# A change to a kernel

A Trainium2 kernel in Tile. Each change is traced through the code before it is run; then its result is given, and at the end why.

## The reference

~~~python
import numpy as np
def setup_inputs():
    m, k, n = 4096, 4096, 4096
    return {
        "a": np.random.randn(m, k).astype(np.float32),
        "b": np.random.randn(k, n).astype(np.float32),
        "bias": np.random.randn(n).astype(np.float32),
    }
def reference(a: np.ndarray, b: np.ndarray, bias: np.ndarray) -> np.ndarray:
    return np.tanh(np.matmul(a, b) + bias)
import numpy as _np_drawn
_drawn = setup_inputs
def setup_inputs():
    _np_drawn.random.seed(43460892)
    return _drawn()
~~~

## The kernel

This version passes the check below. Parts that the changes do not touch are left out, as marked.

~~~python
import heapq
from bisect import bisect_left, insort
from contextlib import ExitStack
import concourse.bass as bass
import concourse.tile as tile
from concourse import mybir
from concourse._compat import with_exitstack
from concourse.bass import ds
P = 128
QP = 32
NB = 512
NH = NB // 2
NCW = 2 * NB
T = 16
TB = 4
TP = T // 2
G = 2
WARM = 11
fp32 = mybir.dt.float32
fp16 = mybir.dt.float16
ADD = mybir.AluOpType.add
SUB = mybir.AluOpType.subtract
TANH = mybir.ActivationFunctionType.Tanh
PLACES = 51
UNITS = {"big": 4, "out": 2, "half": 1}
TWO = 1
KEPT = ((), ("s1", "a22", "s4"), ("a11", "a12", "s3", "s2", "s1", "a22", "s4"), ())
# ... lines 28 to 38 stand in the diff
    (0, 1, 2, 2, 2, 2, 2, 2),
    (0, 3, 3, 3, 3, 3, 3, 3),
)
BASIS = ("a11", "a12", "a22", "s2")
STORED = BASIS + ("s1", "s3", "s4")
Q_ORDER = (0, 2, 1, 3)
class Buf:
    def __init__(self, name, shape, dtype=fp16, cls="big", atoms=1):
        self.name, self.shape, self.dtype, self.cls = name, shape, dtype, cls
        self.atoms = range(atoms)
        self.writer, self.readers = {}, {}
        self.users = 0
        self.place = self.tile = None
        self.due = None
    def __getitem__(self, key):
        return self.tile[key]
class Place:
    def __init__(self, whole, at, units, over=None):
        self.whole, self.at, self.units, self.over = whole, at, units, over
        self.box = over.box if over and over.units < 4 else {}
        self.mate = None
class Places:
# ... lines 61 to 72 left out
    def give(self, place):
# ... lines 74 to 77 left out
        else:
            line.append(place)
class Bank:
    def __init__(self, index):
        self.index = index
        self.atoms = range(2)
        self.writer, self.readers = {}, {}
        self.pe, self.rest = None, set()
        self.make = self.tile = None
    def __getitem__(self, key):
        if self.tile is None:
            self.tile = self.make(self.index)
# ... lines 90 to 96 stand in the diff
    LATE = 0.1
    FAR = 50.0
    def __init__(self):
        self.ops = []
        self.bufs = []
        self.last_pe = None
    def buf(self, *args, **kw):
        buf = Buf(*args, **kw)
        self.bufs.append(buf)
        return buf
    def add(self, eng, dur, emit, reads=(), writes=(), nbytes=0, hw=True, soft=None, early=0.0, lead=0.0, reach=1e9, after=None, rate=None):
# ... lines 108 to 113 stand in the diff
        for group, writing in ((reads, False), (writes, True)):
            for access in group:
                buf, atoms = access if isinstance(access, tuple) else (access, access.atoms)
                if isinstance(buf, Bank):
                    if eng == "PE":
                        preds |= buf.rest
                        buf.rest = set()
                        buf.pe = op
                        buf.writer, buf.readers = {}, {}
                        continue
                    if buf.pe:
                        preds.add(buf.pe)
# ... lines 126 to 139 left out
        op.bufs = [b for b in seen if b.cls]
# ... lines 141 to 146 left out
        op.preds = preds
        op.succs = []
# ... lines 149 to 154 left out
    def rank(self):
# ... lines 156 to 159 left out
        for op in self.ops:
            if op.soft is not None:
                after = max((p.due + p.dur + self.lag_between(p, op) for p in op.preds), default=op.due)
# ... lines 163 to 166 left out
    def schedule(self):
# ... lines 168 to 170 left out
        for i, b in enumerate(self.bufs):
            if b.users:
                b.order = (b.due, i)
                insort(queue[b.cls], b.order)
        ready = {e: [] for e in ("PE", "DVE", "ACT", "POOL", "SP")}
        busy = dict.fromkeys(ready, 0.0)
        pipes = ([], [])
        clock = [0.0, 0]
        events = [(0.0, -1, 0)]
        for op in self.ops:
            op.left = len(op.preds)
            op.ready = 0.0
# ... lines 183 to 188 stand in the diff
            near = (at_pe[0] + (op.early or 1e9), 0)
            for b in want:
                until = min(b.order, near)
                e4, e2, e1 = (bisect_left(queue[cls], until) for cls in UNITS)
                w, h, q = places.room()
                same = sum(x.cls == b.cls for x in want) - 1
                q2 = max(0, (e1 - q + 1) // 2)
                if b.cls == "big":
                    e2 = min(e2, max(0, SMALL - small[0]))
                    ok = w > max(same, e4 + max(0, (e2 + q2 - h + 1) // 2))
                elif b.cls == "out":
# ... lines 200 to 224 left out
        while events:
            now = events[0][0]
            while events and events[0][0] <= now + 1e-9:
                _, n, kind = heapq.heappop(events)
# ... lines 229 to 231 left out
                elif kind == 4:
                    op = self.ops[n]
                    flow(now)
                    pipes[op.hw].append([op.lag - 2.0, op])
                    next_flow(now)
                elif kind == 1:
                    op = self.ops[n]
                    done += 1
                    for b in op.bufs:
                        b.users -= 1
                        if not b.users:
# ... lines 243 to 248 stand in the diff
                                heapq.heappush(events, (now, s.n, 2))
                elif kind == 2:
                    op = self.ops[n]
                    insort(ready[op.eng], (op.due, op.n))
            for eng, waiting in ready.items():
                if busy[eng] > now + 1e-9:
# ... lines 255 to 260 stand in the diff
                    for b in op.bufs:
                        if b.place is None:
                            b.place = places.take(UNITS[b.cls])
                            small[0] += b.cls == "out"
                            queue[b.cls].remove(b.order)
                    op.start = now
                    if eng == "PE":
                        at_pe[0] = op.due
                    end = now + op.dur
# ... lines 270 to 275 stand in the diff
                    heapq.heappush(events, (op.done, n, 1))
                    for s in op.succs:
                        s.ready = max(s.ready, end if s.eng == eng else op.done)
                        s.left -= 1
                        if not s.left:
                            heapq.heappush(events, (s.ready, s.n, 2))
                    break
        assert done == len(self.ops), (done, len(self.ops))
        return sorted(self.ops, key=lambda op: (op.start, op.n))
# ... lines 285 to 292 left out
):
    nc = tc.nc
    M, K = a.shape
# ... lines 296 to 298 left out
    NP = M // (2 * P)
    KQ = K // 4
    singles = ctx.enter_context(tc.tile_pool(name="singles", bufs=1))
    places = ctx.enter_context(tc.tile_pool(name="places", bufs=1))
    psum = ctx.enter_context(tc.tile_pool(name="psum", bufs=1, space=bass.MemoryType.PSUM))
    dram = ctx.enter_context(tc.tile_pool(name="dram", bufs=1, space=bass.MemoryType.DRAM))
    ctx.enter_context(tc.manual_schedule())
    plan = Plan()
    add, new = plan.add, plan.buf
    def fixed(name, shape, dtype):
        buf = Buf(name, shape, dtype, cls=None)
        buf.tile = singles.tile(shape, dtype, name=name)
        return buf
    def bank_tile(i):
        return psum.tile([P, NB], fp32, name=f"ps_{i}", tag=f"ps_{i}")
# ... lines 314 to 329 stand in the diff
        buf.tile = dram.tile([P, 2, NB], fp32, name=f"state_{i}")
        states.append(buf)
    zeros = fixed("zeros", [P, NB], fp16)
    ident = fixed("ident", [P, P], fp16)
    LO, HI = ds(0, NH), ds(NH, NH)
    HALF = (LO, HI)
    def dve(n, emit, reads, writes, wide=False, **kw):
        add("DVE", 0.15 + n / (960 if wide else 1900), emit, reads, writes, **kw)
    def act(n, emit, reads, writes, **kw):
        add("ACT", 0.17 + n / 1200, emit, reads, writes, **kw)
    def tt(o, x, y, op, n, reads, writes, wide=True, **kw):
        dve(n, lambda: nc.vector.tensor_tensor(out=o(), in0=x(), in1=y(), op=op), reads, writes, wide, **kw)
    def copy(o, x, n, reads, writes, **kw):
        act(n, lambda: nc.scalar.copy(o(), x()), reads, writes, **kw)
    def at(buf, *key):
        key = key if len(key) > 1 else key[0] if key else slice(None)
        return lambda: buf[key]
    ALL = slice(None)
# ... lines 348 to 358 left out
    def transpose(dst, src, h=1, t0=0):
# ... lines 360 to 370 left out
    def load_rows(tl, srcs, nbytes, rate=325e3):
        def emit():
            for q in Q_ORDER:
                src, key = srcs(q)
                nc.gpsimd.dma_start(out=tl[(ds(q * QP, QP), *key)], in_=src)
        add("POOL", 4 * 0.55, emit, (), (tl,), nbytes=nbytes, hw=False, rate=rate)
    def natural(pair, kept, own=False):
        s = {}
        for name in ("a11", "a22", "a21", "a12"):
            r, h = int(name[1]) - 1, int(name[2]) - 1
            tl = new("nat", [P, 4, T * QP])
            s[name] = new(name, [P, T, P], atoms=2)
            def srcs(q, r=r, h=h):
                src = a[ds((2 * pair + r) * P, P), ds(q * KQ + h * T * QP, T * QP)]
                return src.rearrange("(mb p) k -> p mb k", p=QP), ()
            load_rows(tl, srcs, P * T * P * 4)
            for u in range(2):
                def emit(dst=s[name], tl=tl, u=u, h=h):
                    transpose(dst[ALL, ALL, ds(u * 2 * QP, 2 * QP)], tl[ALL, ds(2 * u, 2), ALL], h)
                add("DVE", turn_time(1024, h), emit, (tl,), ((s[name], (u,)),))
        if own:
            asum(s, "s3", "a11", "a21", SUB)
        asum(s, "s1", "a21", "a22", ADD)
        asum(s, "s2", "s1", "a11", SUB)
        if not own:
            asum(s, "s3", "a11", "a21", SUB, over="a21")
# ... lines 397 to 424 stand in the diff
        s[name] = s[over] if over else new(name, [P, T, P], atoms=2)
        tt(at(s[name]), at(x), at(y), op, T * P, (x, y), (s[name],), wide=False)
# ... lines 427 to 444 stand in the diff
        if isinstance(pq[0][name], Skew):
            x, y = pq[0][name].x, pq[0][name].y
            v = new("v" + name, [P, TP, P], cls="out")
            z = new("z" + name, [P, T, P], atoms=2)
# ... lines 449 to 459 stand in the diff
        for o, i, x, k, w, l, op in (
            (y, 0, q, lo, q, hi, ADD), (y, 1, y, lo, p, lo, SUB),
            (z, 0, p, lo, q, lo, SUB), (z, 1, p, hi, y, hi, SUB),
        ):
            tt(
                at(o, ALL, (lo, hi)[i]), at(x, ALL, k), at(w, ALL, l), op, TP * P,
                [(v, (0,) if v is y and k is lo and v is x else (1,)) if v is y else v for v in (x, w)],
                ((o, (i,)),), wide=False,
# ... lines 468 to 477 stand in the diff
        }
    class Block:
        def __init__(self, bufs, j=None):
            self.bufs, self.j = bufs, j
            self.n = TB // len(bufs)
        def part(self, i, of, half=None):
            nt = TB // of
            buf, t0 = self.bufs[i * nt // self.n], i * nt % self.n
            cols = ALL if half is None else (LO, HI)[half]
            js = (0, 1) if half is None else (half,)
            if self.j is None:
                return buf, (ALL, ds(t0, nt), cols), [2 * t + h for t in range(t0, t0 + nt) for h in js]
# ... lines 490 to 492 left out
        def parts(self, half=None):
            return [self.part(i, len(self.bufs), half) for i in range(len(self.bufs))]
        def deps(self, half=None):
            return [(buf, atoms) for buf, _, atoms in self.parts(half)]
        def tile(self, t, half=None):
            buf, key, _ = self.part(t, TB, half)
            return buf[key][:, 0]
    def block(name):
        return Block([new(name, [P, TB, NB], atoms=2 * TB)])
    def load_b(buf, c, k0, nt, j=None, t0=0, early=0.0):
        dx, dt = (1, QP) if k0 >= TB else (TB, 1)
        n, first = (2 * NB, c * NCW) if j is None else (NB, c * NCW + j * NB)
        k1 = k0 - k0 % TB
        off = b.offset + (k1 * QP + (k0 - k1) * dt) * N + first
        one = nt == 1
# ... lines 508 to 514 stand in the diff
                dst = buf[ds(q * QP, QP)]
# ... lines 516 to 522 stand in the diff
        bop[name, blk] = block(name)
        load_b(bop[name, blk].bufs[0], c, (int(name[1]) - 1) * T + blk * TB, TB, int(name[2]) - 1, early=early)
    def subtract(o, x, y, half=(None,) * 3, early=0.0):
        of = max(len(v.bufs) for v in (o, x, y))
        for i in range(of):
            (ob, ok, oa), (xb, xk, xa), (yb, yk, ya) = (v.part(i, of, h) for v, h in zip((o, x, y), half))
            n = TB // of * (NB if half[0] is None else NH)
            tt(
                at(ob, *ok), at(xb, *xk), at(yb, *yk), SUB, n,
                ((xb, xa), (yb, ya)), ((ob, oa),), wide=False, early=early,
            )
    def bsum(bop, name, blk, early=0.0):
        x, y = {"t1": ("b12", "b11"), "t2": ("b22", "t1"), "t3": ("b22", "b12"), "t4": ("b21", "t2")}[name]
        x, y = bop[x, blk], bop[y, blk]
        bop[name, blk] = bop["b12", blk] if name == "t3" else block(name)
        subtract(bop[name, blk], x, y, early=early)
    def bsums(bop, blk, early=0.0):
        for name in ("t1", "t2", "t3", "t4"):
            bsum(bop, name, blk, early)
    class Quarter:
        def __init__(self, block=None, half=0, buf=None, i=0):
            self.block, self.half, self.buf, self.i = block, half, buf, i
            self.bufs = block.bufs if block else [buf]
        def part(self, i, of, _=None):
# ... lines 547 to 550 left out
        def deps(self):
            return self.block.deps(self.half) if self.block else [(self.buf, (self.i,))]
        def tile(self, t):
            return self.block.tile(t, self.half) if self.block else self.buf[ALL, self.i * TB + t, ALL]
    def fine_right(bop, name, keep_raw=False, early=0.0):
        fine = {}
        tiles = [new(f"{k}{name}", [P, TP, NH], atoms=2) for k in ("f1", "f2", "f4", "f3")[:3 + keep_raw]]
        for i in range(2):
            (q11, q12), (q21, q22) = ([Quarter(bop[name, r + i], h) for h in range(2)] for r in (0, 2))
            f1, f2, f4 = (Quarter(buf=tl, i=i) for tl in tiles[:3])
            f3 = Quarter(buf=tiles[3], i=i) if keep_raw else q12
            for o, x, y in ((f1, q12, q11), (f2, q22, f1), (f3, q22, q12), (f4, q21, f2)):
                subtract(o, x, y, (0, 0, 0), early)
            for p, v in {"p1": q11, "p2": q21, "p3": q22, "p7": f3, "p5": f1, "p6": f2, "p4": f4}.items():
                fine[p, i] = v
        return fine
    def product(bank, left, right, t0, nt, start=False):
        for k in range(t0, t0 + nt, TB):
            rb = right[k // TB]
            def emit(k=k, rb=rb):
                for t in range(TB):
                    nc.tensor.matmul(
                        bank[ALL], left[ALL, k + t, ALL], rb.tile(t),
                        start=start and k == t0 and t == 0, stop=k + t == t0 + nt - 1,
                        skip_group_check=True,
                    )
            add("PE", TB * 0.2158, emit, ((left, left.atoms), *rb.deps()), (bank,))
    def fine_product(bank, half, left, right, p):
        buf, at_ = left[p]
        for i in range(2):
            rb = right[p, i]
            def emit(i=i, rb=rb):
                for t in range(TB):
                    nc.tensor.matmul(
                        bank[ALL, HALF[half]], buf[ALL, at_ * TP + i * TB + t, ALL], rb.tile(t),
                        start=False, stop=i == 1 and t == TB - 1, skip_group_check=True,
                    )
# ... lines 588 to 600 left out
        to = {}
# ... lines 602 to 615 left out
        o, w, buf, atom = place("d")
# ... lines 617 to 623 left out
        oy, wy, _, _ = place("y")
        tt(oy, at(be, ALL, LO), at(u), ADD, NH, ((be, (0,)), u), (wy,))
        oz, wz, _, _ = place("z")
        tt(oz, at(al, ALL, HI), at(s), ADD, NH, ((al, (1,)), s), (wz,))
        oo, wo, _, _ = place("o")
# ... lines 629 to 639 left out
    def load_bias(c):
        k = {}
        k["b1"] = new("bias", [P, 2, NB], fp32, atoms=2)
        src = bias[ds(c * NCW, NCW)]
        add(
            "SP", 0.34,
            lambda: nc.sync.dma_start(
                out=k["b1"][ALL].rearrange("P a b -> P (a b)"),
                in_=bass.AP(tensor=src.tensor, offset=src.offset, ap=[[0, P], *src.ap]),
            ),
            (), (k["b1"],), nbytes=P * NCW * 4,
        )
        return k
    def finish_bias(k):
        b1 = k["b1"]
        tt(at(b1, ALL, 1), at(b1, ALL, 1), at(b1, ALL, 0), SUB, NB, ((b1, (0, 1)),), ((b1, (1,)),))
        k["e"] = e = new("edge", [P, 2, NB], fp32, atoms=2)
        for i in range(2):
            tt(at(e, ALL, i, LO), at(b1, ALL, i, HI), at(b1, ALL, i, LO), SUB, NH, ((b1, (i,)),), ((e, (i,)),))
            dve(NH, lambda i=i: nc.vector.memset(e[ALL, i, HI], 0.0), (), ((e, (i,)),))
# ... lines 660 to 665 left out
    def work(duo, name, s, part=None, last=True):
        d, c, k, bop, pair = duo, duo.c, duo.k, duo.bop, duo.pairs[s]
        left, right, bank = {
            "P1": ("a11", "b11", D), "P2": ("a12", "b21", D), "P7": ("s3", "t3", I), "P6": ("s2", "t2", Z),
            "P5": ("s1", "t1", C), "P3": ("s4", "b22", C), "P4": ("a22", "t4", Z),
        }[name]
        bank = bank[s]
# ... lines 673 to 678 left out
        t0, nt = (0, T) if part is None or name == "P3" else (part * TP, TP)
        start = name == "P1" or (name == "P7" and part != 1)
        product(bank, a_[left], [bop.get((right, i)) for i in range(4)], t0, nt, start)
        b1 = k["b1"]
# ... lines 683 to 752 left out
    def run_duo(d, before):
        d.p7, d.p5, d.u, d.wait = [None] * 2, [None] * 2, [None] * 2, [False] * 2
# ... lines 755 to 797 left out
        d.p5 = [None] * 2
        d.p5 = fine(d.a, d.bop, d.right["P5"], "P5", "s1", edge(d.k, 1), lambda: p6_early(d, 0))
        finish_p6(d, 0)
        work(d, "P2", 0)
        d.p7 = fine(d.a, d.bop, d.right["P7"], "P7", "s3", None, lambda: work(d, "P6", 1))
# ... lines 803 to 809 left out
    class Fine:
        def __init__(self, pq, name, right, duo, kept, const=None):
            self.left, self.right = fine_left(pq, name, duo, kept), right
            self.al, self.be = self.here = next_banks()
            self.pre, self.edge, self.deps = const or (at(zeros, ALL, LO), None, (zeros,))
        def run(self, bank, half, p):
            fine_product(bank, half, self.left, self.right, p)
        def first(self):
            al, be = self.al, self.be
            copy(at(be, ALL, LO), self.pre, NH, self.deps, ((be, (0,)),))
            self.run(be, 0, "p1")
            copy(at(al, ALL, LO), at(be, ALL, LO), NH, ((be, (0,)),), ((al, (0,)),))
        def second(self):
            al, be = self.al, self.be
            self.u = new("u", [P, NH], fp32, "half")
            self.run(al, 0, "p2")
            self.run(be, 0, "p6")
            if self.edge:
                tt(at(al, ALL, HI), at(be, ALL, LO), self.edge, ADD, NH, ((be, (0,)), *self.deps), ((al, (1,)),))
            else:
                copy(at(al, ALL, HI), at(be, ALL, LO), NH, ((be, (0,)),), ((al, (1,)),))
            copy(at(self.u), at(be, ALL, LO), NH, ((be, (0,)),), (self.u,))
        def third(self):
            al, be, u = self.al, self.be, self.u
            self.run(be, 0, "p7")
            tt(at(u), at(be, ALL, LO), at(u), SUB, NH, ((be, (0,)), u), (u,))
            self.run(al, 1, "p5")
            tt(at(be, ALL, HI), at(al, ALL, HI), at(u), ADD, NH, ((al, (1,)), u), ((be, (1,)),))
        def fourth(self):
            self.run(self.be, 0, "p4")
            self.run(self.al, 1, "p3")
    class Plain:
        def __init__(self, pq, name, right, pre=None, here=None):
            self.left, self.right, self.pre = [s[name] for s in pq], right, pre
            self.fresh = not pre and not here
            self.here = here or next_banks()
        def run(self, s, part):
            bank = self.here[s]
            if self.pre and not part:
                src, dep = self.pre(s)
                copy(at(bank), src, NB, dep, (bank,))
            product(bank, self.left[s], self.right, part * TP, TP, self.fresh and not part)
        def first(self):
            self.run(0, 0)
        def second(self):
            self.run(0, 1)
        def third(self):
            self.run(1, 0)
        def fourth(self):
            self.run(1, 1)
    ring, kept_banks = [0, 1, 2, 3], []
    def next_banks():
        i = next(i for i in ring if i not in kept_banks)
        ring.remove(i)
        ring.append(i)
        return banks[2 * i], banks[2 * i + 1]
    def finish_in(tl, s, row, col):
        act(NB, lambda: nc.scalar.activation(tl[ALL, s], tl[ALL, s], TANH), ((tl, (s,)),), ((tl, (s,)),), soft=2.0)
        add(
            "SP", 0.34,
            lambda: nc.sync.dma_start(out=out[ds(row * P, P), ds(col, NB)], in_=tl[ALL, s]),
            ((tl, (s,)),), (), nbytes=P * NB * 4, soft=1.0,
        )
# ... lines 873 to 889 stand in the diff
            tl = new("nat", [P, 2, 2 * T * QP])
            def srcs(q, u=u):
                src = a[ds((2 * pair + r) * P + u * 2 * QP, 2 * QP), ds(q * KQ, KQ)]
                return src.rearrange("(mb p) k -> p mb k", p=QP), ()
            load_rows(tl, srcs, P * T * P * 4, 362e3)
            for h, dst in enumerate(pq):
                def emit(dst=dst, tl=tl, u=u, h=h):
                    transpose(dst[ALL, ALL, ds(u * 2 * QP, 2 * QP)], tl[ALL, ALL, ds(h * T * QP, T * QP)], h)
                add("DVE", turn_time(1024, h), emit, (tl,), ((dst, (u,)),), soft=SOFT)
    def fetch_fine(pq, name, pairs, fine):
        duo = min(pairs) // 2
        if fine and (name, duo) in skewed:
            pq[0][name] = pq[1][name] = Skew(name, duo)
            return
        for s, p in zip(pq, pairs):
            s.update(fetch((name,), p))
    def uppers(c, i, pairs):
        if not set(pairs) <= stored:
            return [upper(p) for p in pairs]
        pq = [{}, {}]
        fetch_fine(pq, "a11", pairs, True)
        fetch_fine(pq, "a12", pairs, i < SECONDS[c])
        return pq
    def lowers(c, pairs, fine):
        if not set(pairs) <= whole:
# ... lines 915 to 920 stand in the diff
        if pair in stored:
            return fetch(("a11", "a12"), pair)
        s = {}
        natural_rows(pair, 0, s)
        keep(pair, s, ("a11", "a12"))
        return s
    def others(c, pair, fine):
        if pair in whole:
            return fetch(("s3", "s2", "s1", "a22", "s4"), pair)
        if pair in stored:
            s = fetch(("a22", "s2", "a11", "a12"), pair)
# ... lines 932 to 942 left out
        if c < NC - 1 and (pair in SUMS or c > 1):
            spare = [name for p, name in (("P7", "s3"), ("P5", "s1"), ("P3", "s4")) if p in fine and name in KEPT[c]]
# ... lines 945 to 948 left out
    def step(one, after):
        one.first()
        if waiting:
            waiting.pop()(one.second)
        else:
            one.second()
        def rest(between):
            one.third()
            between()
            one.fourth()
            for s, bank in enumerate(one.here):
# ... lines 960 to 971 stand in the diff
                    Fine(pq, "a12", rights["P2"], min(pairs) // 2, "a12" in KEPT[c]),
                    lambda s, bank: finish_two(bank, st, s, 2 * pairs[s], c * NCW),
                )
                return
            kept_banks.remove(here[0].index // 2)
            ring.remove(here[0].index // 2)
            ring.append(here[0].index // 2)
            one = Plain(pq, "a12", [bop["b21", i] for i in range(4)], here=here)
            step(one, lambda s, bank: finish(bank, 2 * pairs[s], c * NCW))
        for i, pairs in enumerate(duos):
            pq = held if i == 0 and held else uppers(c, i, pairs)
            duo = min(pairs) // 2
            one = Fine(pq, "a11", rights["P1"], duo, "a11" in KEPT[c], ramp(k, 0))
# ... lines 985 to 1003 stand in the diff
            return lambda s: (at(tl, ALL, s), ((tl, (s,)),))
        for i, pairs in enumerate(duos):
            duo = min(pairs) // 2
            if i:
                st = new("st", [P, 2, NB], fp32, atoms=2)
                add(
                    "SP", 0.34,
                    lambda st=st, duo=duo: nc.sync.dma_start(out=st[ALL], in_=states[duo][ALL]),
                    (states[duo],), (st,), nbytes=P * NCW * 4, reach=REACH,
                )
            p7 = new("p7", [P, 2, NB], fp32, atoms=2)
            cs = new("cs", [P, 2, NB], fp32, atoms=2)
            fine = ("P6", "P7", "P5", "P4", "P3")[5 - RISE[c][i]:]
            pq = lowers(c, pairs, fine)
            def make(name, pq, src, right, const=None, start=None, fine=fine, duo=duo):
                if name in fine:
                    return Fine(pq, src, rights[name], duo, src in KEPT[c], const)
                return Plain(pq, src, [bop[right, i] for i in range(4)], start)
            def after_seven(s, bank, p7=p7):
                copy(at(p7, ALL, s), at(bank), NB, (bank,), ((p7, (s,)),))
            def after_six(s, bank, st=st, fine=fine):
# ... lines 1025 to 1033 left out
            def after_four(s, bank, st=st, pairs=pairs, fine=fine):
                if "P4" in fine:
                    finish_sum(bank, st, s, 2 * pairs[s] + 1, c * NCW)
                else:
                    finish(bank, 2 * pairs[s] + 1, c * NCW)
            def after_three(s, bank, cs=cs, pairs=pairs, fine=fine):
                if "P3" in fine:
                    finish_sum(bank, cs, s, 2 * pairs[s], c * NCW + NB)
                else:
                    finish(bank, 2 * pairs[s], c * NCW + NB)
            for p in ("P7", "P6", "P5", "P4", "P3"):
                if p in fine and p not in rights:
# ... lines 1046 to 1052 stand in the diff
    bop, aq, spill = {}, {}, {}
    nobank = {}
    rows4 = [(m, j) for m in range(4) for j in range(2)]
    swapped = [(m, j) for m in (1, 0, 3, 2) for j in range(2)]
    H1 = (2, 0, 1, 3)
    g0, g1 = range(4), range(4, 8)
    def mb(m, j):
        return banks[2 * (m % 4) + j]
    for m in range(8):
        for h in range(2):
            aq[m, h] = new(f"o{m}{h}", [P, T, P], atoms=4)
# ... lines 1064 to 1070 left out
    first = new("first", [P, 4, 4, TB * QP], atoms=4)
    for m in g0:
        src = a[ds(m * P, P), :].rearrange("p (q k) -> p q k", q=4)[:, :, ds(0, TB * QP)]
# ... lines 1074 to 1077 left out
    add(
        "POOL", 0.5,
        lambda: nc.gpsimd.affine_select(
            out=ident[ALL], in_=ident[ALL], compare_op=mybir.AluOpType.is_equal, fill=0.0,
            base=0, pattern=[[-1, P]], channel_multiplier=1,
        ),
        (ident,), (ident,), lead=5.0,
    )
    def both_columns(h, blk):
        bufs = [new(f"b{h + 1}", [P, 2, 2, NB], atoms=TB * 2) for _ in range(2)]
# ... lines 1088 to 1102 stand in the diff
        def srcs(q):
            src = a[ds(m * P, nrow * P), ds(q * KQ + h * T * QP + t0 * QP, nk * QP)]
            return src.rearrange("(mb p) k -> p mb k", p=QP), ()
        load_rows(tl, srcs, nrow * P * nk * P * 4, {TB: 194e3, TP: 265e3, T: 325e3}[nk])
        for r in range(nrow):
            def emit(r=r):
                transpose(aq[m + r, h][ALL, ds(t0, nk), ALL], tl[ALL, ds(4 * r, 4), ALL], h, t0)
            add(
                "DVE", turn_time(P * nk, h, t0), emit, (tl,),
                ((aq[m + r, h], range(t0 // TB, (t0 + nk) // TB)),),
# ... lines 1113 to 1125 left out
    def mms(todo):
        reads, writes, steps = {}, [], []
        for m, j, kt, start, stop in todo:
# ... lines 1129 to 1132 left out
            buf, _, atoms = rb.part(tb, TB)
# ... lines 1134 to 1136 left out
        def emit():
            for bank, left, t, rb, tb, start, stop in steps:
                nc.tensor.matmul(
                    bank[ALL], left[ALL, t, ALL], rb.tile(tb),
                    start=start, stop=stop, skip_group_check=True,
                )
# ... lines 1143 to 1153 left out
        copy(at(spill[m], ALL, j), at(mb(m, j)), NB, (mb(m, j),), ((spill[m], (j,)),), soft=1.0)
    def take_up(m, j, k=None):
        bank, src = mb(m, j), spill[m]
# ... lines 1157 to 1164 left out
        box = {}
        def emit():
            box["tp"] = tp = psum.tile([P, TB, P], fp16, name="tp", tag=f"ps_{4 + m}")
            for t in range(TB):
                nc.tensor.transpose(tp[:, t, :], first[ALL, m].rearrange("P q (x t) -> P t (q x)", t=TB)[:, t], ident[ALL])
# ... lines 1170 to 1190 left out
        down(m, j, 2, TB, stop=True)
# ... lines 1192 to 1213 left out
    for blk in H1[:3]:
# ... lines 1215 to 1223 left out
    for blk in range(4):
        bsums(bop, blk)
    early = {4, 5, 6, 7, 8, 9, 10, 11, 12, 13, 14, 15}
    stored |= early if TWO == 1 else set(range(NP))
    k, before, held = k0, None, None
    for c in range(NC):
        duos = [[2 * i, 2 * i + 1] for i in ORDER[c]]
        if c >= TWO:
            k = load_bias(c)
            finish_bias(k)
            bop, rights = {}, {}
            for name in ("b11", "b21"):
                for blk in range(4):
                    raw_b(bop, c, name, blk, NEAR)
            rights["P1"] = fine_right(bop, "b11", True, NEAR)
            if SECONDS[c]:
# ... lines 1240 to 1262 stand in the diff
            d.c, d.k, d.bop, d.pairs = c, k, bop, sorted(pairs)
# ... lines 1264 to 1282 stand in the diff
                        fines[name] = fine_right(bop, r)
            d.right = fines
            before = run_duo(d, before)
            held = d.a
    waiting.pop()(lambda: None)
    def place_tile(buf):
        place = buf.place
        if place.units == 4:
            return places.tile(buf.shape, buf.dtype, name=buf.name, tag=f"big{place.whole}")
        if not place.box:
            n = 2 * NB if place.whole < PLACES else NB
            place.box["tile"] = places.tile([P, n], fp32, name="parts", tag=f"big{place.whole}")
        tl = place.box["tile"][ALL, ds(place.at * NH, place.units * NH)]
        return tl.bitcast(fp16).rearrange("p (t m) -> p t m", m=P) if buf.dtype == fp16 else tl
    for op in plan.schedule():
        for buf in op.bufs:
# ... lines 1299 to 1303 left out
def kernel(**inputs):
# ... lines 1305 to 1311 left out
    for name in _INS:
# ... lines 1313 to 1316 left out
        args.append(nc.dram_tensor(f"in_{name}_dram", a.shape, _mybir.dt.from_np(a.dtype), kind="ExternalInput").ap())
    for i, (shape, dtype) in enumerate(_OUTS):
        dt = _mybir.dt.from_np(_np.dtype(dtype))
        args.append(nc.dram_tensor(f"out_{i}_dram", shape, dt, kind="ExternalOutput").ap())
# ... lines 1321 to 1325 left out
~~~

## The check

Each version is built for the chip and then run in the instruction-level simulator with its race detector on. The run must end, and the outputs must be finite and agree with the reference within bounds. A version can fail by a data race, a semaphore race, a deadlock, NaN or inf, wrong values, a read of memory that it has not written, or a refusal by the build. The simulator fills memory that was never written with NaN and refuses most reads of bytes that still belong to an earlier tile. Tile gives a tile its slot at its first write; tiles of one tag take their slots in the order in which the code first writes them, while other ready work may be reordered; a deadlock over slots is found when the kernel is built.

## Change 1, to the kernel above

~~~diff
--- before.py
+++ after.py
@@ -28,11 +28,15 @@
 NEAR = 12.0
 REACH = 20.0
 ORDER = ((2, 3, 4, 5, 6, 7), (7, 6, 5, 0, 4, 1, 3, 2), (2, 0, 1, 3, 4, 5, 6, 7), (7, 6, 5, 4, 3, 2, 1, 0))
-SUMS = tuple(range(14))
+SUMS = tuple(range(16))
 SOFT = 1.5
 BEHIND = 2
+THREE = (False, False, True, True)
+LATER = 6
+PLAIN = (0, 0, 0, 0)
 SMALL = 5
-RISE = ((), (3, 3, 3, 3, 3, 3, 3, 3), (4, 4, 5, 5, 5, 5, 4, 4), (4, 4, 5, 5, 5, 5, 5, 5))
+RING = (16, 8)
+RISE = ((), (3, 3, 3, 3, 3, 3, 3, 3), (3, 4, 4, 4, 4, 4, 4, 4), (3, 4, 4, 4, 4, 4, 4, 4))
 SECONDS = (0, 4, 5, 8)
 STEEP = (
     (0, 1, 1, 1, 1, 1),
@@ -90,7 +94,7 @@
         return self.tile[key]
 class Op:
     __slots__ = (
-        "n", "eng", "dur", "lag", "emit", "preds", "succs", "bufs", "nbytes", "hw", "soft", "early", "lead", "reach",
+        "parts", "n", "eng", "dur", "lag", "emit", "preds", "succs", "bufs", "nbytes", "hw", "soft", "early", "lead", "reach",
         "due", "left", "start", "done", "ready",
     )
 class Plan:
@@ -108,6 +112,7 @@
         op = Op()
         op.n, op.eng, op.dur, op.emit = len(self.ops), eng, dur, emit
         op.nbytes, op.hw, op.soft, op.early, op.lead = nbytes, hw, soft, early, lead
+        op.parts = 4 if dur > 1 and not hw else 1
         op.reach = reach
         op.lag = 2.0 + nbytes / (rate or (375e3 if hw else 325e3)) if nbytes else self.LATE
         preds, seen = set(), {}
@@ -183,6 +188,7 @@
             if not op.left:
                 insort(ready[op.eng], (op.due, op.n))
         done, small = 0, [0]
+        under_way = dict.fromkeys(ready, 0)
         at_pe = [min(op.due for op in self.ops if op.eng == "PE")]
         def fits(op):
             want = [b for b in op.bufs if b.place is None]
@@ -243,6 +249,7 @@
                             places.give(b.place)
                             small[0] -= b.cls == "out"
                     if op.nbytes:
+                        under_way[op.eng] -= op.parts
                         for s in op.succs:
                             s.left -= 1
                             if not s.left:
@@ -255,6 +262,8 @@
                     continue
                 for i, (_, n) in enumerate(waiting):
                     op = self.ops[n]
+                    if op.nbytes and under_way[eng] + op.parts > RING[op.hw]:
+                        break
                     if not fits(op):
                         continue
                     waiting.pop(i)
@@ -270,6 +279,7 @@
                     busy[eng] = end
                     heapq.heappush(events, (end, -1, 0))
                     if op.nbytes:
+                        under_way[eng] += op.parts
                         heapq.heappush(events, (end, n, 4))
                         break
                     op.done = end + op.lag
@@ -314,16 +324,11 @@
     banks = [Bank(i) for i in range(8)]
     for bank in banks:
         bank.make = bank_tile
-    scratch = []
-    for i in range(NP):
-        buf = Buf(f"scratch_{i}", None, cls=None, atoms=len(STORED))
-        buf.tile = dram.tile([P, len(STORED), T, P], fp16, name=f"scratch_{i}")
-        scratch.append(buf)
-    skews = {}
+    scratch = {}
     for i in range(NP // 2):
         for name in STORED:
-            buf = skews[name, i] = Buf(f"skew_{name}_{i}", None, cls=None)
-            buf.tile = dram.tile([P, TP, P], fp16, name=f"skew_{name}_{i}")
+            buf = scratch[name, i] = Buf(f"{name}_{i}", None, cls=None, atoms=5)
+            buf.tile = dram.tile([P, 5, TP, P], fp16, name=f"{name}_{i}")
     states = []
     for i in range(NP // 2):
         buf = Buf(f"state_{i}", None, cls=None)
@@ -397,28 +402,32 @@
         if kept:
             keep(pair, s)
         return s
+    def move(name, duo, first, tl, t0, n, out, **kw):
+        box = scratch[name, duo]
+        dram_, key = (box, range(first, first + n)), (ALL, ds(t0 * TP, n * TP))
+        sb = (tl, range(t0, t0 + n))
+        def emit():
+            far, near = box[ALL, ds(first, n)], tl[key].rearrange("p (n t) m -> p n t m", n=n)
+            nc.sync.dma_start(out=far if out else near, in_=near if out else far)
+        add("SP", 0.34, emit, (sb if out else dram_,), (dram_ if out else sb,), nbytes=P * n * TP * P * 2, **kw)
     def keep(pair, s, names=BASIS, spare=()):
         for name in names:
-            i = STORED.index(name)
-            t = ds(TP, TP) if name in spare else ALL
-            add(
-                "SP", 0.34,
-                lambda i=i, src=s[name], t=t: nc.sync.dma_start(out=scratch[pair][ALL, i, t, ALL], in_=src[ALL, t]),
-                (s[name],), ((scratch[pair], (i,)),), nbytes=P * (TP if name in spare else T) * P * 2,
-                soft=3.0 if names is BASIS else 12.0,
-            )
-    def fetched(pair):
+            soft = 3.0 if names is BASIS else 12.0
+            if pair % 2 == 0:
+                move(name, pair // 2, 1, s[name], 0, 2, True, soft=soft)
+                continue
+            move(name, pair // 2, 3, s[name], 1, 1, True, soft=soft)
+            if name not in spare:
+                move(name, pair // 2, 4, s[name], 0, 1, True, soft=soft)
+    def fetch(names, pair):
         s = {}
-        for name in ("a11", "s2", "a22", "a12"):
-            i = BASIS.index(name)
+        for name in names:
             s[name] = new(name, [P, T, P], atoms=2)
-            add(
-                "SP", 0.34,
-                lambda i=i, dst=s[name]: nc.sync.dma_start(out=dst[ALL], in_=scratch[pair][ALL, i, ALL, ALL]),
-                ((scratch[pair], (i,)),), (s[name],), nbytes=P * T * P * 2,
-            )
-        asum(s, "s1", "s2", "a11", ADD)
-        asum(s, "s3", "a22", "s2", SUB)
+            if pair % 2 == 0:
+                move(name, pair // 2, 1, s[name], 0, 2, False, reach=REACH)
+            else:
+                move(name, pair // 2, 4, s[name], 0, 1, False, reach=REACH)
+                move(name, pair // 2, 3, s[name], 1, 1, False, reach=REACH)
         return s
     def asum(s, name, x, y, op, over=None):
         x, y = s[x], s[y]
@@ -427,18 +436,8 @@
     class Skew:
         def __init__(self, name, duo):
             self.x, self.y = (new(k + name, [P, T, P], atoms=2) for k in "xy")
-            i = STORED.index(name)
-            for tl, half, src, deps in (
-                (self.y, 1, scratch[2 * duo][ALL, i, ds(0, TP)], (scratch[2 * duo], (i,))),
-                (self.y, 0, skews[name, duo][ALL], skews[name, duo]),
-                (self.x, 0, scratch[2 * duo + 1][ALL, i, ds(TP, TP)], (scratch[2 * duo + 1], (i,))),
-                (self.x, 1, scratch[2 * duo][ALL, i, ds(TP, TP)], (scratch[2 * duo], (i,))),
-            ):
-                add(
-                    "SP", 0.34,
-                    lambda tl=tl, half=half, src=src: nc.sync.dma_start(out=tl[ALL, ds(half * TP, TP)], in_=src),
-                    (deps,), ((tl, (half,)),), nbytes=P * TP * P * 2, reach=REACH,
-                )
+            move(name, duo, 0, self.y, 0, 2, False, reach=REACH)
+            move(name, duo, 2, self.x, 0, 2, False, reach=REACH)
     skewed = set()
     def fine_left(pq, name, duo=None, kept=False):
         lo, hi = ds(0, TP), ds(TP, TP)
@@ -449,11 +448,11 @@
             tt(at(v), at(y, ALL, lo), at(y, ALL, hi), ADD, TP * P, (y,), (v,), wide=False)
             for i in range(2):
                 tt(
-                    at(z, ALL, (lo, hi)[i]), at(x, ALL, (lo, hi)[i]), at(y, ALL, lo), SUB, TP * P,
-                    ((x, (i,)), (y, (0,))), ((z, (i,)),), wide=False,
+                    at(z, ALL, (lo, hi)[i]), at(x, ALL, (hi, lo)[i]), at(y, ALL, lo), SUB, TP * P,
+                    ((x, (1 - i,)), (y, (0,))), ((z, (i,)),), wide=False,
                 )
             return {
-                "p1": (y, 1), "p5": (v, 0), "p7": (z, 0), "p6": (y, 0), "p2": (x, 1), "p4": (x, 0), "p3": (z, 1),
+                "p1": (y, 1), "p5": (v, 0), "p7": (z, 0), "p6": (y, 0), "p2": (x, 0), "p4": (x, 1), "p3": (z, 1),
             }
         p, q = (s[name] for s in pq)
         y, z = new("y" + name, [P, T, P], atoms=2), new("z" + name, [P, T, P], atoms=2)
@@ -468,10 +467,7 @@
             )
         if kept and (name, duo) not in skewed:
             skewed.add((name, duo))
-            add(
-                "SP", 0.34, lambda: nc.sync.dma_start(out=skews[name, duo][ALL], in_=y[ALL, hi]),
-                ((y, (1,)),), (skews[name, duo],), nbytes=P * TP * P * 2, soft=12.0,
-            )
+            move(name, duo, 0, y, 1, 1, True, soft=12.0)
         return {
             "p1": (p, 0), "p5": (y, 0), "p7": (z, 0), "p6": (y, 1),
             "p2": (p, 1), "p4": (q, 1), "p3": (z, 1),
@@ -508,7 +504,7 @@
         def emit():
             if one:
                 src = bass.AP(tensor=b.tensor, offset=off, ap=[[KQ * N, 4], [dx * N, QP], [1, n]])
-                nc.gpsimd.dma_start(out=buf[ALL, t0].rearrange("p j n -> p (j n)"), in_=src)
+                nc.gpsimd.dma_start(out=buf[ALL, t0], in_=src)
                 return
             for q in Q_ORDER:
                 src = bass.AP(tensor=b.tensor, offset=off + q * KQ * N, ap=[[dx * N, QP], [dt * N, nt], [1, n]])
@@ -516,7 +512,7 @@
                 nc.gpsimd.dma_start(out=dst.rearrange("p t j n -> p t (j n)") if j is None else dst, in_=src)
         add(
             "POOL", 0.55 * (1 if one else 4), emit, (),
-            ((buf, range(4 * t0, 4 * t0 + 4)) if one else buf,),
+            ((buf, (2 * t0, 2 * t0 + 1)) if one else buf,),
             nbytes=nt * P * n * 4, hw=False, early=early, rate=325e3 if j is not None else 362e3,
         )
     def raw_b(bop, c, name, blk, early=0.0):
@@ -873,17 +869,6 @@
     def finish_sum(bank, part, s, row, col):
         tt(at(part, ALL, s), at(bank), at(part, ALL, s), ADD, NB, (bank, (part, (s,))), ((part, (s,)),), soft=3.0)
         finish_in(part, s, row, col)
-    def fetch(names, pair):
-        s = {}
-        for name in names:
-            i = STORED.index(name)
-            s[name] = new(name, [P, T, P], atoms=2)
-            add(
-                "SP", 0.34,
-                lambda i=i, dst=s[name]: nc.sync.dma_start(out=dst[ALL], in_=scratch[pair][ALL, i, ALL, ALL]),
-                ((scratch[pair], (i,)),), (s[name],), nbytes=P * T * P * 2, reach=REACH,
-            )
-        return s
     def natural_rows(pair, r, s):
         pq = [s.setdefault(f"a{r + 1}{h + 1}", new(f"a{r + 1}{h + 1}", [P, T, P], atoms=2)) for h in range(2)]
         for u in range(2):
@@ -915,6 +900,8 @@
             return [others(c, p, fine) for p in pairs]
         pq = [{}, {}]
         for product, name in (("P7", "s3"), ("P6", "s2"), ("P5", "s1"), ("P4", "a22"), ("P3", "s4")):
+            if product == "P6" and THREE[c]:
+                continue
             fetch_fine(pq, name, pairs, product in fine)
         return pq
     def upper(pair):
@@ -960,12 +947,33 @@
                 after(s, bank)
         waiting.append(rest)
     def pass_one(c, k, bop, rights, duos, held):
-        later = []
+        later, last = [], []
         def finish_two(bank, st, s, row, col):
             o = new("o", [P, NB], fp32, "out")
             tt(at(o), at(bank), at(st, ALL, s), ADD, NB, (bank, (st, (s,))), (o,), soft=3.0)
             act(NB, lambda: nc.scalar.activation(o[ALL], o[ALL], TANH), (o,), (o,), soft=2.0)
             store(o, row, col, NB)
+        def six(i, pq, st, pairs, here):
+            duo = min(pairs) // 2
+            fine = i >= PLAIN[c]
+            fetch_fine(pq, "s2", pairs, fine)
+            def after(s, bank):
+                if fine:
+                    tt(at(st, ALL, s), at(bank), at(st, ALL, s), ADD, NB, (bank, (st, (s,))), ((st, (s,)),))
+                else:
+                    copy(at(st, ALL, s), at(bank), NB, (bank,), ((st, (s,)),))
+                if s and i < len(duos) - 1:
+                    put(st, duo)
+            if fine:
+                one = Fine(pq, "s2", rights["P6"], duo, "s2" in KEPT[c])
+            else:
+                one = Plain(pq, "s2", [bop["t2", i] for i in range(4)], lambda s: (at(st, ALL, s), ((st, (s,)),)))
+            step(one, after)
+        def put(st, duo):
+            add(
+                "SP", 0.34, lambda: nc.sync.dma_start(out=states[duo][ALL], in_=st[ALL]),
+                (st,), (states[duo],), nbytes=P * NCW * 4, soft=3.0,
+            )
         def two(i, pq, st, pairs, here):
             if i < SECONDS[c]:
                 step(
@@ -985,19 +993,21 @@
             st = new("st", [P, 2, NB], fp32, atoms=2)
             def after_one(s, bank, st=st, duo=duo, i=i):
                 copy(at(st, ALL, s), at(bank), NB, (bank,), ((st, (s,)),))
-                if s and i < len(duos) - 1:
-                    add(
-                        "SP", 0.34, lambda: nc.sync.dma_start(out=states[duo][ALL], in_=st[ALL]),
-                        (st,), (states[duo],), nbytes=P * NCW * 4, soft=3.0,
-                    )
+                if s and i < len(duos) - 1 and not THREE[c]:
+                    put(st, duo)
             step(one, after_one)
             later.append((i, pq, st, pairs, one.here))
             if i >= SECONDS[c]:
                 kept_banks.append(one.here[0].index // 2)
             if len(later) > BEHIND:
-                two(*later.pop(0))
+                two(*later[0])
+                last.append(later.pop(0))
+            if THREE[c] and len(last) > LATER:
+                six(*last.pop(0))
         for x in later:
             two(*x)
+        for x in last + later if THREE[c] else ():
+            six(*x)
         return st
     def pass_two(c, k, bop, rights, duos, st):
         def pre(tl):
@@ -1046,7 +1056,8 @@
                     name = {"P7": "t3", "P6": "t2", "P5": "t1", "P4": "t4", "P3": "b22"}[p]
                     rights[p] = fine_right(bop, name, p == "P6" and RISE[c][-1] < 5, NEAR)
             step(make("P7", pq, "s3", "t3"), after_seven)
-            step(make("P6", pq, "s2", "t2", start=pre(st)), after_six)
+            if not THREE[c]:
+                step(make("P6", pq, "s2", "t2", start=pre(st)), after_six)
             step(make("P5", pq, "s1", "t1", ramp(k, 1), lambda s: (at(k["b1"], ALL, s), ((k["b1"], (s,)),))), after_five)
             step(make("P4", pq, "a22", "t4", start=pre(st)), after_four)
             step(make("P3", pq, "s4", "b22", start=pre(cs)), after_three)
@@ -1088,15 +1099,17 @@
         for j in range(2):
             bop[f"b{h + 1}{j + 1}", blk] = Block(bufs, j)
         for i, buf in enumerate(bufs):
-            k = h * T + blk * TB + 2 * i
-            if h or blk:
-                load_b(buf, 0, k, 2)
-            else:
-                for t in range(2):
-                    load_b(buf, 0, k + t, 1, t0=t)
-    for h in range(2):
-        for blk in H1 if h else range(4):
-            both_columns(h, blk)
+            load_b(buf, 0, h * T + blk * TB + 2 * i, 2)
+    for name in ("b11", "b12"):
+        bop[name, 0] = block(name)
+    for t in range(TB):
+        for j in range(2):
+            load_b(bop[f"b1{j + 1}", 0].bufs[0], 0, t, 1, j, t)
+    for blk in range(1, 4):
+        raw_b(bop, 0, "b11", blk)
+        raw_b(bop, 0, "b12", blk)
+    for blk in H1:
+        both_columns(1, blk)
     def land(m, k0, nk, nrow):
         h, t0 = divmod(k0, T)
         tl = new("land", [P, 4 * nrow, nk * QP])
@@ -1240,23 +1253,20 @@
                 rights["P2"] = fine_right(bop, "b21", True, NEAR)
             if before:
                 waiting.append(lambda between, before=before: (before(), between()))
+            def rest():
+                for blk in range(4):
+                    for name in ("b12", "b22"):
+                        raw_b(bop, c, name, blk, NEAR)
+                    bsums(bop, blk, NEAR)
+            if THREE[c]:
+                rest()
+                rights["P6"] = fine_right(bop, "t2", True, NEAR)
             st = pass_one(c, k, bop, rights, duos, held)
-            for blk in range(4):
-                for name in ("b12", "b22"):
-                    raw_b(bop, c, name, blk, NEAR)
-                bsums(bop, blk, NEAR)
+            if not THREE[c]:
+                rest()
             pass_two(c, k, bop, rights, duos[::-1], st)
             before = held = None
             continue
-        if c:
-            k = load_bias(c)
-            finish_bias(k)
-            bop = {}
-            for part in range(2):
-                for blk in (2 * part, 2 * part + 1):
-                    for name in ("b11", "b12", "b22", "b21"):
-                        raw_b(bop, c, name, blk)
-                    bsums(bop, blk)
         fines = {}
         for i, pairs in enumerate(duos):
             d = Duo()
@@ -1264,19 +1274,7 @@
             d.parts = c > 0 and i == 0
             d.last = d.stays = i == len(duos) - 1 and c < TWO - 1
             d.x = STEEP[c][i]
-            if d.parts:
-                d.a = held
-            elif c == 0 or (c == 1 and not set(pairs) <= early):
-                d.a = [
-                    natural(p, c == 1 or p in early, c == 0 and i == 0) if c == 0 or p not in early else fetched(p)
-                    for p in d.pairs
-                ]
-            else:
-                d.a = [fetched(p) for p in d.pairs]
-            if c == 1 and not d.parts:
-                for p, s in zip(d.pairs, d.a):
-                    if p in SUMS:
-                        keep(p, s, ("s1", "s3"))
+            d.a = [natural(p, p in early, i == 0) for p in d.pairs]
             if d.x and not d.parts:
                 for name, r in (("P1", "b11"), ("P7", "t3"), ("P5", "t1"))[:d.x]:
                     if name not in fines:
~~~

### Trace

1. Hunks in order.
 - Constants: `SUMS` 14 to 16, `THREE`, `LATER`, `PLAIN`, `RING`, lower `RISE[2]` and `RISE[3]`.
 - Planner: `op.parts`, `under_way`, and a `break` when a DMA queue is full.
 - DRAM: `scratch[pair]` and `skews` become `scratch[name, duo]`, tile `[P, 5, TP, P]`, 5 atoms.
 - `move` added; `keep` and `fetch` rewritten; `fetched` removed; `Skew` uses two moves; `fine_left` swaps the halves of `x`.
 - `load_b` with `one`: destination `buf[ALL, t0]`, atoms `(2 * t0, 2 * t0 + 1)`.
 - `lowers` skips s2 under `THREE`; `pass_one` gains `six` and `put`; `pass_two` skips P6.
 - First b loads of c = 0 go to separate b11 and b12 blocks.
 - Main loop: `rest` moved before `pass_one` for `THREE`; dead c > 0 code removed.

2. DRAM slots. `keep` writes, for an even pair, slots 1 and 2 from halves 0 and 1. For an odd pair, slot 3 gets half 1 and slot 4 gets half 0 unless the name is spare. `fetch` reads even from 1..2, and odd from 4 into half 0 and 3 into half 1. These agree. `move` selects `ds(t0 * TP, n * TP)`: with t0=0, n=2 that is 16 tiles, split to `[P, 2, 8, 128]`, equal to `box[ALL, ds(1, 2)]`. With t0=1, n=1 it is tiles 8..15. The deps are `range(first, first + n)` of 5 and `range(t0, t0 + n)` of 2. All arguments are bound per call, so no late binding.

3. `Skew`. y takes slots 0,1: half 0 is the skew sum, half 1 the even low half, as before. x takes slots 2,3: half 0 is even high, half 1 odd high, the reverse of before. Is every use turned round? z[0] = x[hi] - y[lo], which is odd high minus the sum; z[1] = x[lo] - y[lo], even high minus the sum. In the first-time form, z[0] = q lo - p lo, taken from q and p of other halves, and z[1] = p hi - y hi.

4. Step 3 misreads z[0]: the unskewed line is `(z, 0, p, lo, q, lo, SUB)` with `lo`, `hi` being slices of the tile. The test that matters is old Skew against new Skew: old z[0] = old x[lo] (odd high) - y[lo]; new z[0] = new x[hi] (odd high) - y[lo]. Equal. Old z[1] = even high - y[lo]; new is equal. Algebra agrees too: the first form has y1 = q lo + q hi - p lo, and q hi - y1 = p lo - q lo. p2 was `(x, 1)`, now `(x, 0)`, even high; p4 was `(x, 0)`, now `(x, 1)`, odd high, matching `"p2": (p, 1), "p4": (q, 1)`. The read atoms `(1 - i,)` follow.

5. Is every slot read after a write? Slot 0 comes from `move(name, duo, 0, y, 1, 1, True...)`, y's half 1, which p6 uses, and the Skew form has p6 at `(y, 0)`. It is read only if `(name, duo) in skewed`. Slot 4 is missing only for spare names. At c = 1, RISE is 3, so `fine` is P5, P4, P3, and of the spare candidates s1 and s4 are in `KEPT[1]`. c = 2 and 3 keep P5 and P3 fine everywhere, so s1 and s4 are read through Skew.
 s3 is not spare at c = 1. At c = 2 position 0 (duo 7) reads it plain, positions 1..7 make slot 0. At c = 3 position 0 is duo 0 with RISE 3: a plain `fetch` of s3 reads slot 4, which was not spared. Position 7 is duo 7, not in `skewed`, so it is fetched whole. Closed.

6. s2 now is read in `pass_one` of c = 2, before that column's `others` could run. `SUMS = tuple(range(16))` makes the condition `pair in SUMS` true for all pairs at c = 1, whose order holds all eight duos. For pairs 4..15, s2 was also kept by `natural` under `BASIS`. The tail of `others` that keeps pairs 0..3 is left out; s2 stands in the fetch list of whole pairs.

7. `six` order. c = 2, i = 0, 1: `later` grows. i = 2: `two(0)`, `last=[0]`. i = 7: `two(5)`, `last` has 6, and 6 > 6 is false. Then `two(6)`, `two(7)`, and `six` for `last + later`, indices 0..7 once each. Does `six` change st before P2 reads it? A step's `after` runs during the following step. `finish_two` of index 7 runs in the step of `six(0)`, and `six(7)`'s update comes only in the first step of `pass_two`. Index 0 has a far gap. st then holds P1 + P6.

8. `put` for i = 0..6 runs at s = 1. `six(6)`'s rest runs in the step of `six(7)`, before any load `in_=states[duo][ALL]` is added, so the plan's edges see write then read. Index 7 is not spilled, and the returned `st` is that of i = 7, first in `duos[::-1]`. In `pass_two`, step P7 completes `six(7)`; P5's `after_five` comes in the step of P4, later than both it and `after_seven`. P4 and P3 are fine at RISE 3, so no `pre(st)` copy runs ahead of `after_five`. The bodies of `after_six` and `after_five` are left out; `after_six` binds only `st` and `fine`, which matches the two-way update repeated in `six`.

9. Right operands. `rest` makes t1, t2, t3 over b12, t4, and `rights["P6"]` uses `keep_raw=True`, so t2 is not overwritten. b11 and b21 fines also keep raw, so the sums and the plain P2 of i >= 5 read true data. At position 0, plain P7 reads raw t3; `fine_right` for t3 overwrites q12 only at position 1, added after P7's `third` and `fourth`. P6 is in no `fine` list, and where `lowers` skips s2 the P6 step is skipped too, so no KeyError arises.

10. Banks for `six`: at c = 2, indices 5, 6, 7 keep banks, three of four ring entries; `two` removes each. All are free before `six(0)` calls `next_banks`. `Fine` opens with a copy from `zeros` and uses `start=False`. The Trainium skill's PSUM page says such a matmul adds only where the bit is set; the earlier full-bank `start` matmuls clear and set bits across the columns, and no later `start` leaves columns unset.

11. Space. The pool still has 51 places. When P6 begins: t1, t2, t3, b22, t4 are 20, P6 fines 4, st 8, bias and edge 2: 34, leaving 17 for left operands. While P2 runs, b21 and its fines take 8, b11 and its fines 8, st up to 8. The planner may defer the other loads through `early`; its admission rule is partly left out, so a stall there, caught by `assert done`, cannot be wholly excluded.

12. `RING`: `hw` True gives 8, False 16; parts are 4 or 1, so one op always fits an empty queue. Each DMA adds at issue and subtracts at its kind-1 event, so `break` waits for an event that exists. `parts` is in `__slots__`.

13. First loads. `load_b(bufs[0], 0, t, 1, j, t)`: n = 512, first = j*512, dx = 4, off = t*N + first; source `[4, 32, 512]` into `buf[ALL, t]`, `[128, 512]`. Atoms 2t, 2t+1 of 8 match `Block.part`. The cast from fp32 stays on GpSimd, which the Trainium skill's DMA page requires. Blocks 1..3 use `raw_b` with k0 = 4, 8, 12. `bsum` with b22 in two buffers and b12 in one: of = 2, t0 = 0 and 2 of the single buffer, shapes `[P, 2, 512]`.

14. The main loop's c = 0 `natural(p, p in early, i == 0)` equals the old arguments there. Nothing printed uses `fetched` or `skews` afterwards.

15. No fault is found. The riskiest new access is the plain s3 fetch of slot 4 at c = 3, closed by `fine` at c = 1 lacking P7. The remaining risk is planner space and hidden bodies. The forecast is a pass.

Verdict before the run: it passes the check (chance of passing: 82 in 100).

### Result

The version read memory that it had not written, or went out of bounds.

~~~text
RuntimeError: Attempt to read data for sbuf tensor a12_1251 (id: 112) accessed memory that's partially uninitialized
~~~

## Trying a fix

The message names an SBUF tile, `a12_1251`, read when only part of it was written. Both `natural` and `natural_rows` build a12 by two transposes into `ds(u * 2 * QP, 2 * QP)`, columns 0..63 and 64..127 of all 16 tiles, with atoms 0 and 1. The new `move` takes these atoms for tiles 0..7 and 8..15. For an odd pair, `keep` stores half 0 with `range(0, 1)`, so it waits only for u=0, yet reads all 128 columns; the plan may issue it before u=1. Half 1 likewise omits u=0. The old `keep` depended on the whole `s[name]`. A store must wait for both atoms. `move` is the common place, covering a11, a22 and both callers; loads may keep half atoms, since they write by tiles.

~~~diff
--- before.py
+++ after.py
@@ -406,5 +406,5 @@
         box = scratch[name, duo]
         dram_, key = (box, range(first, first + n)), (ALL, ds(t0 * TP, n * TP))
-        sb = (tl, range(t0, t0 + n))
+        sb = tl if out else (tl, range(t0, t0 + n))
         def emit():
             far, near = box[ALL, ds(first, n)], tl[key].rearrange("p (n t) m -> p n t m", n=n)
~~~

Every store now follows both transposes, so no column of a12, a11 or a22 is unwritten when read. The skew store also waits for y's half 0, which its half 1 needs already, so no cycle arises. Tile lifetimes can shift slightly, and the first fault may have hidden trouble in the new `six` or in the 51 places; dependences in left-out bodies remain the main doubt. A pass is likely. Chance of passing: 77 in 100.

The patched version passed the check.

The pass bears out that stores by half tiles missed a column half. The patch cures this and adds no needless wait: the sums are written whole, and the skew store's half 1 of `y` already needs half 0. Only the stores of buffers that are written by columns need both atoms named; `y`'s may name atom 1 alone. The wider dependency could also be passed in from `keep`. The patched version was not run on a chip.

## Why change 1 failed

The deciding rule is the plan's: a read of a `Buf` is ordered only behind writers of the atoms it names, and an index carries no meaning of its own. The lines of `add` that look up the writers are left out; the printed unpacking of `buf, atoms` points to the rule, and the message and the passing patch bear it out. Before the change, `keep` named the whole buffer, `(s[name],)`, so differing meanings of an atom did no harm. By the code a chip would be harmed: stale columns would go to `scratch` and later be fetched as left operands (not run).

The trace in hindsight. Step 2 stopped too early. It wrote "The deps are `range(first, first + n)` of 5 and `range(t0, t0 + n)` of 2", checking that counts and slices agreed, and assumed that atom 0 of a left operand means tiles 0..7 to every user. The printed `emit` in `natural`, with `((s[name], (u,)),)` beside a column slice, shows otherwise. The removed `keep` named all atoms even when `t` cut the store to half the tiles.

Step 5 asked whether each DRAM slot was written before its read, but never whether the SBUF source of the slot-3 and slot-4 stores was complete. Step 15 therefore ranked the slot-4 fetch as riskiest and missed the store that fills the slot.

Step 3 also reversed the sign of the first-time z[0], which step 4 put right, and step 7 named `finish_two` for index 7, though at c = 2 `SECONDS[2]` is 5 and that index ends in `finish`; neither slip bears on the failure.

To carry over. When a change narrows a declared dependency from a whole buffer to some atoms, compare what each atom index covers for every access of that buffer that it must be ordered with, here every writer, with the bytes that the narrowed access touches.
